# A change to a kernel

A Trainium2 kernel in raw Bass. Each change is traced through the code before it is run; then its result is given, and at the end why.

## The inputs

From the reference program:

~~~python
D_MODEL = 1024
BATCH = 1
SEQ = 256
DEPTH = 1
GRID_W = 64
CTX_LEN = 256
SSD_EXPAND = 2
D_INNER = SSD_EXPAND * D_MODEL
SSD_HEADDIM = 64
SSD_HEADS = D_INNER // SSD_HEADDIM
SSD_GROUPS = 4
SSD_STATE = 128
SSD_CONV = 5
SSD_CHUNK = 128
D_BC = SSD_GROUPS * SSD_STATE
D_XBC = D_INNER + 2 * D_BC
POOL_WINDOWS = (2, 4, 8, 16)
POOL_WIDTH = D_MODEL
POOL_GROUPS = len(POOL_WINDOWS)
POOL_GROUP_DIM = POOL_WIDTH // POOL_GROUPS
IN_SPLITS = (D_INNER, D_INNER + D_XBC, D_INNER + D_XBC + 2 * SSD_HEADS,
             D_INNER + D_XBC + 2 * SSD_HEADS + POOL_WIDTH)
IN_COLS = IN_SPLITS[-1] + 2 * D_MODEL
MOE_GROUPS = 4
MOE_EXPERTS_PER_GROUP = 8
MOE_EXPERTS = MOE_GROUPS * MOE_EXPERTS_PER_GROUP
MOE_TOP_K = 2
D_EXPERT = 512
MOE_BLOCK = 256
DEEPNORM_ALPHA = (2.0 * DEPTH) ** 0.25
DEEPNORM_BETA = (8.0 * DEPTH) ** -0.25
NORM_EPS = 1e-5
DEPTH_2 = 2
D_FF = 2816
GLA_HEADS = 4
GLA_DK = 64
GLA_DV = 128
GLA_QK = GLA_HEADS * GLA_DK
GLA_V = GLA_HEADS * GLA_DV
NA_KH = 8
def setup_inputs(seed=0):
    out = dict(first_inputs(seed))
    for name, value in second_inputs(seed + 1).items():
        if name != "x":
            out[name + "_2"] = value
    return out
def setup_inputs(seed=0):
    import zlib
    import numpy as np
    out = dict(_drawn_inputs(seed))
    spreads = {}
    factors = {'ctx': 3.426,
     'b_gate': 3.067,
     'conv_b': 5.387,
     'd_skip': 8.0,
     'b_router_group': 8.0,
     'b_router_expert': 3.37,
     'gla_wg2_b_2': 2.858,
     'gla_norm_g_2': 8.0,
     'mla_q_norm_g_2': 8.0,
     'mla_kv_norm_g_2': 8.0,
     'na_rpb_2': 5.151}
    for name, (base, spread) in spreads.items():
        noise = np.random.default_rng([zlib.crc32(name.encode()), seed]).standard_normal(out[name].shape)
        drawn = base * np.exp(spread * noise) if base else spread * noise
        out[name] = __import__('jax').numpy.asarray(drawn.astype(out[name].dtype))
    for name, factor in factors.items():
        out[name] = (out[name] * factor).astype(out[name].dtype)
    return out
~~~

## The kernel

This version passes the check below. Parts that the changes do not touch are left out, as marked.

~~~python
from contextlib import ExitStack
import concourse.bass as bass
from concourse import mybir
import numpy as np
F32 = mybir.dt.float32
F32R = mybir.dt.float32r
U32 = mybir.dt.uint32
ALU = mybir.AluOpType
ACT = mybir.ActivationFunctionType
AX = mybir.AxisListType
MUL, ADD, SUB, MIN, MAX = ALU.mult, ALU.add, ALU.subtract, ALU.min, ALU.max
ALPHA1 = 2.0 ** 0.25
# ... lines 13 to 25 left out
CST = [("ident", 128), ("triu", 128), ("tril", 128), ("rsw", 64), ("cos", 256), ("sin", 256), ("pool", 1024),
# ... lines 27 to 33 left out
def constants():
# ... lines 35 to 38 left out
    put("ident", np.eye(128, dtype=np.float32))
# ... lines 40 to 57 left out
    put("pool", np.broadcast_to(p.reshape(1, 1024), (128, 1024)))
# ... lines 59 to 69 left out
    put("iota8", np.broadcast_to(8.0 - np.arange(8, dtype=np.float32)[None], (128, 8)))
    put("iotar", np.broadcast_to(np.arange(128, dtype=np.float32)[None], (128, 128)))
# ... lines 72 to 85 left out
    def of(self, *name):
        assert not self.known or name in self.at, name
        return self.sem, self.at.get(name, 0)
# ... lines 89 to 100 left out
    def then_inc(self, sem, n):
        return self
# ... lines 103 to 105 left out
        self.e, self.K, self.seen, self.jobs, self.at, self.tick = e, K, {}, [], 0, tick
        self.enter("main")
    def wait_ge(self, sem, n):
        if n > self.seen.get(sem.name, 0):
            self.seen[sem.name] = n
            if self.e:
                self.e.wait_ge(sem, n)
# ... lines 113 to 134 left out
class Tensor(Engine):
    def __init__(self, e, K):
        super().__init__(e, K, K.pe)
        self.lo, self.hi, self.bi, self.holder = 0, 8, 0, [None] * 8
    def mm(self, o, w, x, start, stop, skip=False):
        if not self.e:
            return NOTHING
        if skip:
            return self.e.matmul(o, w, x, start=start, stop=stop, skip_group_check=True)
        return self.e.matmul(o, w, x, start=start, stop=stop)
    def tr(self, o, a):
# ... lines 146 to 148 left out
        return self.e.transpose(o, a, self.K.ident[sp:sp + q, sp:sp + q])
# ... lines 150 to 153 left out
    def warm(self, i, n):
        for _ in range(n):
            self.mm(self.K.banks[i][:, 0:128], self.K.ident[:, :], self.K.ident[:, :], True, True)
    def bank(self, *name, lo=None, hi=None):
        lo, hi = self.lo if lo is None else lo, self.hi if hi is None else hi
# ... lines 159 to 167 left out
        self.K.bank_of[name] = i
        return self.K.banks[i], held
    def weights(self, name, lead, row, kt, col, cols, split, runs=False):
        K, j = self.K, self.take()
# ... lines 172 to 177 left out
        if split:
            return j, Split(view(K.HR[:, j % NSLOT, :]), view(K.LR[:, j % NSLOT, :]))
# ... lines 180 to 185 left out
    def tt(self, o, a, b, op):
        return self.e.tensor_tensor(o, a, b, op) if self.e else NOTHING
# ... lines 188 to 207 left out
class Vector(Elementwise):
# ... lines 209 to 214 left out
    def cut(self, upto):
        K, ring = self.K, self.ring
        while self.ncut <= min(upto, len(ring.plan) - 1):
            j = self.ncut
            name, lead, row, kt, col, cols, split, runs = ring.plan[j]
            if split:
# ... lines 221 to 225 left out
                self.tt(K.LR[:, j % NSLOT, 0:n], ring.raw(j)[:, 0:n], K.HR[:, j % NSLOT, 0:n].bitcast(F32),
                        SUB).then_inc(*K.dve("lo", ring.name, j))
# ... lines 228 to 235 left out
class Scalar(Engine):
    def __init__(self, e, K):
        super().__init__(e, K, K.act)
    def act(self, o, a, f, **k):
        return self.e.activation(o, a, f, **k) if self.e else NOTHING
# ... lines 241 to 246 left out
    def cut(self, upto):
        K, ring = self.K, self.ring
        while self.ncut <= min(upto, len(ring.plan) - 1):
            j = self.ncut
            name, lead, row, kt, col, cols, split, runs = ring.plan[j]
            if split:
# ... lines 253 to 256 left out
                self.act(K.HR[:, j % NSLOT, 0:n], ring.raw(j)[:, 0:n],
# ... lines 258 to 261 left out
class Sync(Engine):
# ... lines 263 to 266 left out
    def cst(self, key, dst, rows=128, off=0, n=None):
        n = n or dict(CST)[key]
        return self.dma(dst, self.K.dram["cst"][0:rows, COFF[key] + off:COFF[key] + off + n])
    def load(self, upto):
        K, ring = self.K, self.ring
# ... lines 272 to 305 left out
        self.hi, self.lo = hi, lo
# ... lines 307 to 327 left out
def prod(T, o, w, ws, x, xs, first, last, skip=False):
# ... lines 329 to 353 left out
def linear_pe(T, K, tag, name, lead, kt, c0, nt, x, n, row=0, xk=None, bg=True, per=None, after=None, wide=1,
              begun=None):
# ... lines 356 to 417 left out
def conditioning_pe(T, K, job, s):
# ... lines 419 to 435 left out
    if s in job.turns:
# ... lines 437 to 443 left out
        for m in range(n):
            r = T.mm(turned[:, :, m, :], K.mrow[:, 128 * m:128 * m + 128],
                     K.ident[:, :].rearrange("p (q c) -> p q c", q=4)[:, :, 0:4], True, True)
# ... lines 447 to 458 left out
def conditioning_dve(V, K, job, s):
    pe, dve = K.pe, K.dve
    if s in job.turns:
        x = job.turns[s]
        rows = K.ps("turned", x.part)[:, 0:4 * x.tiles].rearrange("p (t v) -> p t v", v=4)
        V.wait_ge(*pe.of("turned", x.part))
        for t in range(0, x.tiles, 8):
            at = x.at + t
            V.stt(job.dst[:, at:at + 8, :], rows[:, t:t + 8, job.v0:job.v0 + 2], job.factors.get(at // 8, 1.0),
                  job.bias[:, at:at + 8].unsqueeze(2).broadcast_to([128, 8, 2]), MUL,
# ... lines 469 to 486 left out
def scaled_dve(V, K, tag, k, n, tmp):
    V.wait_ge(*K.act.of(tag, "hi", k))
    V.tt(K.AL[:, k * n:(k + 1) * n], tmp[:, k % 2, 0:n], K.AH[:, k * n:(k + 1) * n].bitcast(F32),
         SUB).then_inc(*K.dve(tag, "lo", k))
# ... lines 491 to 502 left out
def mean_pe(T, K, tag, x, n, bank=7):
    T.hi = 7
# ... lines 505 to 550 left out
    T.hi, T.bi = 8, 7
def norm_act(S, K, tag, x, n, eps, sq, post, meanwhile=None):
# ... lines 553 to 568 left out
def norm_dve(V, K, tag, x, n, pre, post, meanwhile=None):
    pe, dve, act = K.pe, K.dve, K.act
    V.wait_ge(*pe.of(tag, "mean"))
    for k in range(8):
        V.tt(x[:, k, :], x[:, k, :], K.ps(tag, "mean")[:, 0:n], SUB).then_inc(*dve(tag, "centred", k))
# ... lines 574 to 598 left out
    T.hi = 5
# ... lines 600 to 644 left out
def centred_dve(V, K, tag, x, n):
    def before(m):
        if m >= 5:
            V.wait_ge(*K.pe.of(tag, "mean"))
            for k in ((7, 0, 1, 2), (3, 4, 5), (6,))[m - 5]:
                V.wait_ge(*K.dve.last)
                V.tt(x[:, k, :], x[:, k, :], K.ps(tag, "mean")[:, 0:n], SUB).then_inc(*K.dve(tag, "centred", k))
# ... lines 652 to 663 left out
    T.hi, T.bi = 8, 7
# ... lines 665 to 675 left out
    S.act(row, row, ACT.Sqrt, bias=K.eps[:, eps:eps + 1]).then_inc(*act(tag, "root"))
    for k in range(8):
        post(k)
def level_dve(V, K, tag, x, n, post):
    pe, dve, act = K.pe, K.dve, K.act
    drow, row = K.stat[:, 0:n // 4], K.spread[:, 0:n // 4]
    def shifted(k):
        V.wait_ge(*pe.of(tag, "shift"))
        V.tt(x[:, k, :], x[:, k, :], K.ps(tag, "shift")[:, 0:n], SUB).then_inc(*dve(tag, "shifted", k))
# ... lines 685 to 690 left out
    V.tt(row, K.ps(tag, "var")[:, 0:n // 4], row, SUB).then_inc(*dve(tag, "var row"))
# ... lines 692 to 716 left out
class Kern:
    def __init__(self, nc, dram, out, ctx):
# ... lines 719 to 732 left out
        self.HR = sb("HR", [128, NSLOT, SLOT], F32R, halves)
# ... lines 734 to 745 left out
        self.ident = sb("ident", [128, 128], F32)
# ... lines 747 to 764 left out
        self.one, self.route = One(self), Route(self)
# ... lines 766 to 799 left out
    def counted(self):
        self.known = True
        for p in self.parts.values():
            for t in p.values():
                t.n, t.known = 0, True
def setup_sp(D, K):
    D.dma(K.vec[:, :], K.dram["vec"]).then_inc(K.loaded["first"], 16)
    D.cst("ident", K.ident[:, :]).then_inc(K.loaded["first"], 16)
    D.enter("first")
    D.load(len(D.ring.plan))
    D.enter("main")
    D.j = 0
    D.load(1)
    for half, key in ((0, "x"), (4, "x2")):
        for at, name in ((256, "xT"), (0, "ctxT")):
            D.dma(K.X[:, half:half + 4, at:at + 256],
                  K.dram[name][half * 128:half * 128 + 512].rearrange("(k p) n -> p k n",
                                                                      p=128)).then_inc(K.loaded[key], 16)
def setup_pool(G, K):
    for t, v in ((K.onesD[:, :], 1.0 / 1024), (K.ones[:, :], 1.0), (K.eps[:, 0:1], 1e-5), (K.eps[:, 1:2], 1e-6),
                 (K.eps[:, 2:3], 1e-6 / ALPHA2 ** 2), (K.pick[:, :, :], 0.0), (K.hot[:, :], 0.0)):
        G.fill(t, v).then_inc(*K.pool("constants"))
    G.wait_ge(*K.pool.last)
    for g in range(4):
        G.fill(K.pick[32 * g:32 * g + 1, g, :], 1.0).then_inc(*K.pool("constants"))
        G.wait_ge(*K.pool.last)
    G.fill(K.hot[:, 1:2], 1.0).then_inc(*K.pool("constants"))
def setup_act(S, K):
    S.wait_ge(K.loaded["first"], 32)
    S.wait_ge(*K.dve.of("cs zero"))
    for i, key in enumerate(("c", "cc", "c2", "cc2")):
        S.act(K.CS[:, :, i], K.v(key, 0, 8), ACT.Silu).then_inc(*K.act("cs"))
def setup_dve(V, K):
    dve = K.dve
    V.fill(K.CS[:, :, :], 0.0).then_inc(*dve("cs zero"))
    V.wait_ge(K.loaded["first"], 32)
    for key, n in (("b_ada", 1), ("ada_b", 2)):
        for i in range(n):
            for g in ((1, 4), (1, 4, 7))[n - 1]:
                b = K.v(key, 72 * i + 8 * g, 8)
                V.ts(b, b, 1.0, None, ADD).then_inc(*dve())
            for g, x in ({}, GATES)[n - 1].items():
                b = K.v(key, 72 * i + 8 * g, 8)
                V.ts(b, b, x, None, MUL).then_inc(*dve())
    V.wait_ge(*dve.last)
class One:
    def __init__(self, K):
        self.ctx = ExitStack()
        NAR = 19588
        late = ExitStack()
        K.sb("past", [128, 8192], F32, late)
        v8 = Split(*(K.sb(f"v8{q}", [128, 2048], F32R, late) for q in "hl"))
        late.close()
        A = Arena(K.sb("ar1", [128, NAR], F32, self.ctx), NAR)
        self.xsC, self.xsL = A.get(16, 256), A.get(16, 256)
        self.BT, self.CT = A.get(4, 512), A.get(4, 256)
        self.dtT, self.aT, self.acs = A.get(512), A.get(512), A.get(512)
        self.tokC, self.tokL, self.dtL = A.get(2, 64), A.get(2, 64), A.get(2, 64)
        self.triu, self.tril = K.X[:, 6, 0:128], K.X[:, 6, 128:256]
        base = A.at
        self.tmp = A.get(2, 512)
        self.e1, self.e2, self.e3, self.negA = A.get(512), A.get(512), A.get(512), A.get(1)
        self.pads = [A.get(2, 260) for _ in range(3)]
        self.accs = [A.get(2, 256) for _ in range(2)]
        A.at = base
        self.Bk = A.get(2, 128)
        sets = (Arena(K.whole[1][:, 0:2, :].rearrange("p i n -> p (i n)"), 2 * SLOT), A)
        self.xd, self.S0, self.CB = ([a.get(*dims) for a in sets] for dims in ((2, 2, 512), (2, 512), (2, 384)))
        self.SEG = [A.get(384) for _ in range(NB)]
        self.EC = [K.X[:, i, 0:256] for i in range(NB)]
        A.at = base
        self.gates = self.xsC
        self.u = self.BT.rearrange("p a b -> p (a b)").rearrange("p (m n) -> p m n", m=8)
        self.pc = A.get(1024)
        self.P0, self.P1 = [A.get(4, 80) for _ in range(2)], [A.get(4, 80) for _ in range(2)]
        self.df = K.X[:, :, 0:256]
        self.sil, self.sq = [A.get(256) for _ in range(2)], [A.get(256) for _ in range(2)]
        self.rz, self.merged = A.get(256), A.get(8, 256)
        self.gt = [A.get(256) for _ in range(2)]
        self.h = K.A.view(8, 512)
# ... lines 880 to 885 stand in the diff
        self.ctx.close()
    def item(self, n):
        a = n % 4
        return 2 * (n // 4) + a % 2, (a % 2) ^ (a // 2)
    def parts(self, d):
        if d == 0:
            return [(slice(0, 256), slice(0, 256), 0), (slice(128, 256), slice(256, 384), 1)]
        return [(slice(0, 128), slice(0, 128), 0), (slice(0, 256), slice(128, 384), 1)]
def xbc_sp(D, K):
    o = K.one
    D.load(D.ring.first["xbc"] + 3)
    D.wait_ge(*K.act.of("h1", "hi", 6))
    for key, dst in (("triu", o.triu), ("tril", o.tril)):
        D.cst(key, dst).then_inc(K.loaded["tri"], 16)
R64 = slice(0, 64)
def xbc_pe(T, K):
    o, pe = K.one, K.pe
    T.mark("xbc")
    linear_pe(T, K, "dt", "w_in", None, 8, 5120, 1, o.h, 512, xk=row_ready(K, "h1"), bg=False)
    linear_pe(T, K, "xbc", "w_in", None, 8, 2048, 6, o.h, 512)
    T.wait_ge(*K.dve.of("decays"))
    b, held = T.bank("tok")
    for w in held:
        T.wait_ge(*w)
    T.turn(b, [(src[0:64, s + j * 128:s + j * 128 + 128], 64 * (2 * i + j))
               for i, (src, s) in enumerate(((o.e1, 0), (o.acs, 256), (o.dtT, 256))) for j in range(2)]
           ).then_inc(*pe("tok"))
    linear_pe(T, K, "xbc2", "w_in", None, 8, 2816, 14, o.h, 512, bg=False)
    linear_pe(T, K, "xbc3", "w_in", None, 8, 4608, 4, o.hl, 256)
    pe.note("xbc end")
def conv_tiles(P):
    for m in tiles(P, 8, 6):
        yield ("xbc", m), m
    yield None, 6
    for m in tiles(P, 8, 14, bg=False):
        yield ("xbc2", m), 6 + m
    for m in tiles(P, 8, 4):
        yield ("xbc3", m), 20 + m
def xbc_act(S, K):
    o, pe, dve, act = K.one, K.pe, K.dve, K.act
    S.jobs = [K.first]
    S.enter("first")
    S.finish(K.first)
    S.enter("main")
    S.cut(0)
    S.wait_ge(*dve.of("mod", 0))
    for k in range(8):
        S.wait_ge(K.loaded["x" if k < 4 else "x2"], 32)
        if k > 1:
            S.wait_ge(*dve.of("h1", "lo", k - 2))
        S.act(o.tmp[:, k % 2, 256:512], K.X[:, k, 256:512], ACT.Identity, scale=o.sc(k, 0),
              bias=o.sh(k, 0)).then_inc(*act())
        S.wait_ge(*act.last)
        S.wait_ge(*dve.of("h1", "ctx", k))
        S.act(K.AH[:, k * 512:(k + 1) * 512], o.tmp[:, k % 2, :], ACT.Copy).then_inc(*act("h1", "hi", k))
        if k == 4:
            S.cut(1)
    S.jobs = [K.later, K.lead2]
    for _ in tiles(S, 8, 1, bg=False):
        S.wait_ge(*dve.of("dt low"))
        S.act(o.e1[R64], o.e1[R64], ACT.Exp).then_inc(*act("dt exp"))
        S.wait_ge(*dve.of("dt one"))
        S.act(o.e3[R64], o.e2[R64], ACT.Ln).then_inc(*act("dt ln"))
        S.act(o.negA[R64], K.v("alog")[R64], ACT.Exp).then_inc(*act("neg a"))
        S.cut(3)
    S.wait_ge(*dve.of("acs"))
    S.act(o.e1[0:32, 0:256], o.acs[0:32, 0:256], ACT.Exp, bias=o.acs[0:32, 255:256],
# ... lines 953 to 958 stand in the diff
        if m < 16:
            S.act(o.xsC[:, m, :], a[:, 0, :], ACT.Silu).then_inc(*act())
            S.act(o.xsL[:, m, :], a[:, 1, :], ACT.Silu).then_inc(*act("silu", m))
        elif m < 20:
            S.act(o.BT[:, m - 16, :].rearrange("p (s n) -> p s n", s=2), a[:, :, :],
                  ACT.Silu).then_inc(*act("silu", m))
        else:
            S.act(o.CT[:, m - 20, :], a[:, 1, :], ACT.Silu).then_inc(*act("silu", m))
    for name, m in conv_tiles(S):
        if name is None:
            continue
        p, a = o.pads[m % 3], o.accs[m % 2]
        lat = m >= 20
        sl, n = (slice(1, 2), 1) if lat else (slice(0, 2), 2)
        src = K.ps(*name)[:, 0:256 * n].rearrange("p (s n) -> p s n", s=n)
        S.wait_ge(*pe.of(*name))
        if m > 2:
            S.wait_ge(*dve.of("conv", m - 3))
        else:
            S.wait_ge(*K.pool.of("pads"))
        S.act(p[:, sl, 2:258], src, ACT.Copy).then_inc(*act("padded", m))
        K.free(act, *name)
        S.wait_ge(*act.last)
        if m > 1:
            S.wait_ge(*act.of("silu", m - 2))
        S.act(a[:, sl, :], p[:, sl, 0:256], ACT.Identity, scale=K.v("conv_w", m),
              bias=K.v("conv_b", m)).then_inc(*act("tap", m))
        if m:
            silu(m - 1)
    silu(23)
    act.note("xbc end")
def xbc_dve(V, K):
    o, pe, dve, act = K.one, K.pe, K.dve, K.act
    V.jobs = [K.first]
    V.enter("first")
    V.finish(K.first)
    V.enter("main")
    V.cut(0)
    V.wait_ge(*dve.of("mod", 0))
    def context(k):
        V.wait_ge(K.loaded["x" if k < 4 else "x2"], 32)
        if k > 1:
            V.wait_ge(*act.of("h1", "hi", k - 2))
            V.wait_ge(*dve.of("h1", "lo", k - 2))
        V.ts(o.tmp[:, k % 2, 0:256], K.X[:, k, 0:256], o.sc(k, 1), o.sh(k, 1), MUL, ADD).then_inc(*dve("h1", "ctx", k))
    context(0)
    for k in range(8):
        if k < 7:
            context(k + 1)
        scaled_dve(V, K, "h1", k, 512, o.tmp)
        if k == 5:
            V.cut(1)
    V.jobs = [K.later, K.lead2]
    dtT, aT, acs, e1, e2, e3, r = o.dtT, o.aT, o.acs, o.e1, o.e2, o.e3, R64
    for _ in tiles(V, 8, 1, bg=False):
        V.wait_ge(*pe.of("dt", 0))
        V.ts(dtT[r], K.ps("dt", 0)[r, 0:512], K.v("dtb")[r], None, ADD).then_inc(*dve())
        K.free(dve, "dt", 0)
        V.wait_ge(*dve.last)
        V.stt(e1[r], dtT[r], -1.0, dtT[r], MUL, MIN).then_inc(*dve("dt low"))
        V.wait_ge(*act.of("dt exp"))
        V.ts(e2[r], e1[r], 1.0, None, ADD).then_inc(*dve("dt one"))
        V.wait_ge(*dve.last)
        V.stt(aT[r], e2[r], -1.0, e1[r], ADD, SUB).then_inc(*dve())
        V.cut(3)
        V.wait_ge(*act.of("dt ln"))
        V.wait_ge(*dve.last)
        V.tt(e3[r], e3[r], aT[r], SUB).then_inc(*dve())
        V.wait_ge(*dve.last)
        V.stt(dtT[r], dtT[r], 0.0, e3[r], MAX, ADD).then_inc(*dve())
        V.wait_ge(*act.of("neg a"))
        V.ts(o.negA[r], o.negA[r], -1.0, None, MUL).then_inc(*dve())
        V.wait_ge(*dve.last)
        V.ts(aT[r], dtT[r], o.negA[r], None, MUL).then_inc(*dve())
        V.wait_ge(*dve.last)
        for s in (0, 256):
            V.scan(acs[0:32, s:s + 256], K.ones[0:32, 0:256], aT[0:32, s:s + 256]).then_inc(*dve())
            V.scan(acs[32:64, s:s + 256][:, ::-1], K.ones[32:64, 0:256],
# ... lines 1037 to 1042 stand in the diff
            for i, dst in enumerate((o.tokC, o.tokL, o.dtL)):
                V.cp(dst, K.ps("tok")[:, 128 * i:128 * i + 128].rearrange("p (j c) -> p j c", j=2)).then_inc(*dve())
            K.free(dve, "tok")
            continue
        p, a = o.pads[m % 3], o.accs[m % 2]
        sl = slice(1, 2) if m >= 20 else slice(0, 2)
        V.wait_ge(*act.of("tap", m))
        for i in range(1, 5):
            V.stt(a[:, sl, :], p[:, sl, i:i + 256], K.v("conv_w", 24 * i + m), a[:, sl, :], MUL,
                  ADD).then_inc(*dve("conv", m))
            V.wait_ge(*dve.last)
    dve.note("xbc end")
def xbc_pool(G, K):
    for p in K.one.pads:
        G.fill(p[:, :, 0:2], 0.0).then_inc(*K.pool())
        G.fill(p[:, :, 258:260], 0.0).then_inc(*K.pool("pads"))
class Ahead:
    def __init__(self, q):
        self.g, self.r = (q - 2) // 8 + 1, (q - 2) % 8
        self.on = q >= 2 and self.g < 4
def ssd_pe(T, K):
    o, pe, dve, act, pool = K.one, K.pe, K.dve, K.act, K.pool
    meet(T, K, "xbc end", dve, act)
    def held_bank(i, *key):
        b, held = T.hold(i, *key) if i else T.bank(*key)
        for w in held:
            T.wait_ge(*w)
        return b
    def context(g, j):
        T.turn(held_bank(5, "xc", g, j), [(o.xsC[:, 4 * g + q, j * 128:j * 128 + 128], 128 * q) for q in range(4)]
               ).then_inc(*pe("xc", g, j))
    def latents(g, j):
        T.turn(held_bank(5, "xl", g, j), [(o.xsL[:, 4 * g + q, j * 128:j * 128 + 128], 128 * q) for q in range(4)]
               ).then_inc(*pe("xl", g, j))
    def keys(g):
        T.turn(held_bank(0, "bk", g), [(o.BT[:, g, j * 128:j * 128 + 128], 128 * j) for j in range(2)]
               ).then_inc(*pe("bk", g))
    def pairs(g):
        b = held_bank(5, "cb", g)
        for j in range(2):
            r = T.mm(b[:, 256 * j:256 * j + 256], o.BT[:, g, 256 + j * 128:384 + j * 128], o.CT[:, g, :], True, True)
        r.then_inc(*pe("cb", g))
    def state(g, d):
        T.wait_ge(*dve.of("xdc", g))
        T.wait_ge(*act.of("bk", g))
        b = held_bank(5, "s0", g, d)
        for j in range(2):
            r = T.mm(b[:, :], o.Bk[:, j, :], o.xd[g % 2][:, d, j, :], j == 0, j == 1)
        r.then_inc(*pe("s0", g, d))
    def products(n):
        g, todo = n // 16, []
        T.wait_ge(*dve.of("xdl", g))
        T.wait_ge(*act.of("s0", g))
        for x in (n, n + 1):
            hh, d = o.item(x)
            T.wait_ge(*(dve if d == 0 else pool).of("seg", x))
            T.wait_ge(*pool.of("ec", x))
            c = (hh % 8) * 64
            seg, late = o.SEG[x % NB], slice(128, 256)
            early = slice(0, 128)
            parts = [(slice(0, 256), seg[:, 0:256]), (late, seg[:, 256:384])] if d == 0 else \
                [(early, seg[:, 0:128]), (slice(0, 256), seg[:, 128:384])]
            todo.append((hh % 2, [(slice(0, 256), o.S0[g % 2][:, d, c:c + 64], o.EC[x % NB])] + [
                (cols, o.xd[g % 2][:, d, j, c:c + 64], w) for j, (cols, w) in enumerate(parts)]))
        if n % 4 == 0:
            held_bank(6 + n // 4 % 2, "y", n // 4)
        y = K.ps("y", n // 4)
        for k in range(3):
            for x, (half, mms) in enumerate(todo):
                cols, w, moving = mms[k]
                r = T.mm(y[64 * half:64 * half + 64, cols], w, moving, n % 4 == 0 and k == 0, n % 4 == 2 and k == 2)
                if k == 2:
                    r.then_inc(*pe("products", n + x))
    T.hi = 5
    keys(0)
    context(0, 0)
    T.step()
    context(0, 1)
    pairs(0)
    for d in range(2):
        state(0, d)
# ... lines 1124 to 1129 stand in the diff
            bs = [held_bank(0, "decay", x) for x in (n, n + 1)]
# ... lines 1131 to 1138 stand in the diff
        if ahead.on:
            g, r = ahead.g, ahead.r
            if r < 2:
                context(g, r)
            elif r == 2:
                pairs(g)
            elif r == 3:
                keys(g)
            elif r < 6:
                state(g, r - 4)
            else:
                latents(g, r - 6)
    T.hi = 8
    pe.note("ssd end")
def ssd_act(S, K):
    o, pe, dve, act = K.one, K.pe, K.dve, K.act
    def keys(g):
        S.wait_ge(*pe.of("bk", g))
        if g:
            S.wait_ge(*pe.of("s0", g - 1, 1))
        S.act(o.Bk, K.ps("bk", g)[:, 0:256].rearrange("p (j c) -> p j c", j=2), ACT.Copy).then_inc(*act("bk", g))
        K.free(act, "bk", g)
    def state(g, d):
        S.wait_ge(*pe.of("s0", g, d))
        if g > 1:
            S.wait_ge(*pe.of("products", 16 * g - 17))
        S.act(o.S0[g % 2][:, d, :], K.ps("s0", g, d)[:, :], ACT.Copy).then_inc(*act("s0", g))
        K.free(act, "s0", g, d)
    keys(0)
    S.step()
    for d in range(2):
        state(0, d)
    S.step()
    for q in range(32 + LAG):
        n, ahead = 2 * q, Ahead(q)
        for x in (n, n + 1) if q < 32 else ():
            S.wait_ge(*pe.of("decay", x))
            if x >= NB:
                S.wait_ge(*pe.of("products", x - NB))
            S.act(o.EC[x % NB], K.ps("decay", x)[:, 0:256], ACT.Exp).then_inc(*act("ec", x))
            K.free(act, "decay", x)
        for x in (n - 2, n - 1) if 1 <= q <= 32 else ():
            S.wait_ge(*dve.of("diff", x))
            S.act(o.SEG[x % NB], o.SEG[x % NB], ACT.Exp).then_inc(*act("seg", x))
        S.step(q % 2)
        if ahead.on and ahead.r == 3:
            keys(ahead.g)
        if ahead.on and 4 <= ahead.r < 6:
            state(ahead.g, ahead.r - 4)
    act.note("ssd end")
def ssd_dve(V, K):
    o, pe, dve, act = K.one, K.pe, K.dve, K.act
    V.wait_ge(K.loaded["tri"], 32)
    def scaled(key, tok, done, g, j):
        V.wait_ge(*pe.of(key, g, j))
        src = K.ps(key, g, j)[:, :].rearrange("p (h c) -> p h c", h=8)
        for d in range(2):
            by = tok[:, j, 32 * d + 8 * g:32 * d + 8 * g + 8].unsqueeze(2).broadcast_to([128, 8, 64])
            V.tt(o.xd[g % 2][:, d, j, :].rearrange("p (h c) -> p h c", h=8), src, by, MUL).then_inc(*dve(done, g))
        K.free(dve, key, g, j)
    def context(g, j):
        if g > 1:
            V.wait_ge(*pe.of("products", 16 * g - 17))
        scaled("xc", o.tokC, "xdc", g, j)
    def latents(g, j):
        V.wait_ge(*pe.of("s0", g, 1))
        scaled("xl", o.dtL, "xdl", g, j)
    def pairs(g, j):
        V.wait_ge(*pe.of("cb", g))
        b, c = K.ps("cb", g)[:, 256 * j:256 * j + 256], o.CB[g % 2]
        if j == 0:
            V.tt(c[:, 0, 0:128], b[:, 0:128], o.triu, MUL).then_inc(*dve())
            V.cp(c[:, 0, 128:256], b[:, 128:256]).then_inc(*dve())
            V.tt(c[:, 1, 0:128], b[:, 0:128], o.tril, MUL).then_inc(*dve())
        else:
            V.tt(c[:, 0, 256:384], b[:, 128:256], o.triu, MUL).then_inc(*dve())
            V.cp(c[:, 1, 128:256], b[:, 0:128]).then_inc(*dve())
            V.tt(c[:, 1, 256:384], b[:, 128:256], o.tril, MUL).then_inc(*dve("cb", g))
            K.free(dve, "cb", g)
    V.wait_ge(*dve.of("xbc end"))
    context(0, 0)
    V.step()
    context(0, 1)
    for j in range(2):
        pairs(0, j)
    latents(0, 0)
    V.step()
    latents(0, 1)
    for q in range(32 + LAG):
        n, ahead = 2 * q, Ahead(q)
        for x in (n, n + 1) if q < 32 else ():
            hh, d = o.item(x)
            V.wait_ge(*act.of("ec", x))
            if x >= NB:
                V.wait_ge(*pe.of("products", x - NB))
            for src, dst, j in o.parts(d):
                V.ts(o.SEG[x % NB][:, dst], K.ps("decay", x)[:, src],
                     o.tokL[:, j, 32 * d + hh:32 * d + hh + 1], 0.0, SUB, MIN).then_inc(*dve("diff", x))
            K.free(dve, "decay", x)
        for x in (n - 2, n - 1) if 1 <= q <= 32 else ():
            if o.item(x)[1] == 0:
                V.wait_ge(*act.of("seg", x))
                V.wait_ge(*dve.of("cb", x // 16))
                V.tt(o.SEG[x % NB], o.SEG[x % NB], o.CB[x // 16 % 2][:, 0, :], MUL).then_inc(*dve("seg", x))
        V.step(q % 2)
        if ahead.on:
            g, r = ahead.g, ahead.r
            if r < 2:
                context(g, r)
            elif r < 4:
                pairs(g, r - 2)
            elif r >= 6:
                latents(g, r - 6)
        if q > LAG and (q - LAG) % 2 == 1:
            m = (n - 2 * LAG) // 4
            V.wait_ge(*pe.of("products", 4 * m + 3))
            V.stt(o.xsL[:, m, :], o.xsL[:, m, :], K.v("dskip", m), K.ps("y", m)[:, 0:256], MUL,
                  ADD).then_inc(*dve("y", m))
            K.free(dve, "y", m)
    dve.note("ssd end")
def ssd_pool(G, K):
    o, act, pool = K.one, K.act, K.pool
    meet(G, K, "xbc end", K.pe, K.act)
    for q in range(33):
        n = 2 * q
        for x in (n, n + 1) if q < 32 else ():
            G.wait_ge(*act.of("ec", x))
            G.tt(o.EC[x % NB], o.EC[x % NB], o.CT[:, x // 16, :], MUL).then_inc(*pool("ec", x))
        for x in (n - 2, n - 1) if q else ():
            if K.one.item(x)[1] == 1:
                G.wait_ge(*act.of("seg", x))
                G.wait_ge(*K.dve.of("cb", x // 16))
                G.tt(o.SEG[x % NB], o.SEG[x % NB], o.CB[x // 16 % 2][:, 1, :], MUL).then_inc(*pool("seg", x))
    pool.note("ssd end")
def merge_sp(D, K):
    meet(D, K, "ssd end")
    D.cst("pool", K.one.pc).then_inc(K.loaded["pool"], 16)
def merge_pe(T, K):
    o, pe, dve, act, pool = K.one, K.pe, K.dve, K.act, K.pool
    T.mark("merge")
    meet(T, K, "ssd end")
    linear_pe(T, K, "u", "w_in", None, 8, 5184, 8, o.hl, 256)
    T.hi = 7
    ssq, held = T.hold(7, "ssq")
    for w in held:
        T.wait_ge(*w)
    def square_sum(m):
        T.wait_ge(*act.of("ysq", m))
        sums_pe(T, K, ssq, o.sq[m % 2], 256, m == 0, m == 15).then_inc(*pe("ssq", m))
    linear_pe(T, K, "z", "w_in", None, 8, 0, 16, o.hl, 256, after=lambda m: square_sum(m - 1) if m else None)
    square_sum(15)
    T.hi = 8
    linear_pe(T, K, "mgate", "w_in", None, 8, 6208, 16, o.hl, 256)
    pe.note("h1 read")
    b, held = T.bank("rz")
    for w in held:
        T.wait_ge(*w)
    T.wait_ge(*dve.of("rz row"))
    spread_pe(T, K, b, K.stat, 256).then_inc(*pe("rz"))
    j, w = T.weights("pool_rows", None, 0, 8, 0, 256, False)
    T.wait_ge(*T.ring.landed(j))
    T.wait_ge(*pool.of("df"))
    for g in range(4):
        b, held = T.bank("yp", g)
        for h in held:
            T.wait_ge(*h)
        for i in range(2):
            for k in range(2):
# ... lines 1307 to 1313 left out
    linear_pe(T, K, "yb", "w_branch_b", None, 8, 0, 8, o.v8, 256,
              xk=lambda k: [act.of("v8", k), dve.of("v8", k)])
    T.finish(K.later)
    T.finish(K.lead2)
    T.lo = 0
# ... lines 1319 to 1321 left out
def merge_act(S, K):
    o, pe, dve, act, pool = K.one, K.pe, K.dve, K.act, K.pool
# ... lines 1324 to 1353 left out
    for m in range(8):
        S.wait_ge(*pe.of("yp", m // 2))
        S.act(o.v8.hi[:, m, :], K.ps("yp", m // 2)[:, m % 2 * 256:m % 2 * 256 + 256], ACT.Copy,
              scale=K.v("pscale", m)).then_inc(*act("v8", m))
# ... lines 1358 to 1371 left out
def merge_dve(V, K):
    o, pe, dve, act, pool = K.one, K.pe, K.dve, K.act, K.pool
# ... lines 1374 to 1384 left out
    for m in range(16):
        V.wait_ge(*act.of("yv", m))
        V.stt(o.yv.lo[:, m, :], o.xsL[:, m, :], K.v("ng", m), o.yv.hi[:, m, :].bitcast(F32), MUL,
              SUB).then_inc(*dve("yv", m))
    for m in range(8):
        V.wait_ge(*act.of("v8", m | 1))
        V.stt(o.v8.lo[:, m, :], K.ps("yp", m // 2)[:, m % 2 * 256:m % 2 * 256 + 256], K.v("pscale", m),
              o.v8.hi[:, m, :].bitcast(F32), MUL, SUB).then_inc(*dve("v8", m))
# ... lines 1393 to 1399 left out
    def merged_split(m):
        V.wait_ge(*act.of("vm", m))
        V.tt(o.vm.lo[:, m, :], o.merged[:, m, :], o.vm.hi[:, m, :].bitcast(F32), SUB).then_inc(*dve("vm", m))
# ... lines 1403 to 1417 left out
def merge_pool(G, K):
    o, dve, act, pool = K.one, K.dve, K.act, K.pool
# ... lines 1420 to 1429 left out
    for m in range(8):
# ... lines 1431 to 1443 left out
        else:
# ... lines 1445 to 1447 left out
            then(G.cp(a[:, 1:4, c], a[:, 0:1, c].broadcast_to([128, 3, 64])))
# ... lines 1449 to 1460 left out
        then(G.tt(d, d, uu, SUB))
# ... lines 1462 to 1543 left out
def route_act(S, K):
# ... lines 1545 to 1554 left out
    for q in range(2):
        for j in range(2):
            S.wait_ge(*K.pe.of("htk", j, q))
            S.act(K.few.rows(K.few.HTK.hi, j, q), K.few.turned(j, q), ACT.Copy).then_inc(*act("htk", j, q))
# ... lines 1559 to 1563 left out
def route_dve(V, K):
# ... lines 1565 to 1574 left out
    def over(x, n):
        return x.broadcast_to([128, 2, n])
    def first_of(x, n, out, m):
# ... lines 1578 to 1580 left out
        then(V.tt(k, out, o.iota[:, 0:n].unsqueeze(1).broadcast_to([128, 2, n]), MUL))
# ... lines 1582 to 1586 left out
    then(V.tt(o.ex, L, over(o.mx, 4), SUB), "group")
    groups = o.oh.unsqueeze(3).broadcast_to([128, 2, 4, 8])
# ... lines 1589 to 1593 left out
    then(V.tt(o.w0, o.m2, o.m1, SUB), "second")
# ... lines 1595 to 1604 left out
    for out, x in ((o.MK, o.o1), (o.WT, o.t8)):
        V.tt(out.rearrange("p j (g e) -> p j g e", g=4), x.unsqueeze(2).broadcast_to([128, 2, 4, 8]), groups,
             MUL).then_inc(*dve())
    V.wait_ge(K.loaded["sel"], 16)
    V.tt(o.bsel, o.bsel, K.ident[:, :], SUB).then_inc(*dve("mask"))
# ... lines 1610 to 1645 left out
def join(T, K):
    T.mm(K.banks[0][:, 0:32], K.ident[:, :], K.ones[:, 0:32], True, True).then_inc(K.joined, 1)
# ... lines 1648 to 1655 left out
class Every:
    def __init__(self, K):
# ... lines 1658 to 1664 left out
        self.v8 = K.A.view(8, 256)
# ... lines 1666 to 1675 left out
def every_pe(T, K):
    o, r, pe, dve, act = K.every, K.route, K.pe, K.dve, K.act
    early_landed(T, K)
    T.lo, T.hi, T.holder = 0, 4, [None] * 8
# ... lines 1680 to 1682 left out
    for e in range(0, 32, 2):
# ... lines 1684 to 1686 left out
        for i in range(2):
            m = T.mm(b[:, 256 * i:256 * i + 256], K.ident[0:32, e + i:e + i + 1].broadcast_to([32, 128]),
# ... lines 1689 to 1706 left out
    for e in range(32):
        for p in range(2):
# ... lines 1709 to 1713 left out
            for i in range(2):
# ... lines 1715 to 1718 left out
                for k in range(8):
                    x = prod(T, b[:, 0:256], w, (slice(None), k, slice(i * 128, i * 128 + 128)), o.v8,
# ... lines 1721 to 1724 left out
            for i in range(2):
                for k in range(8):
                    x = prod(T, bs[i][:, 256:512], w, (slice(None), k, slice(i * 128, i * 128 + 128)), o.v8,
# ... lines 1728 to 1736 left out
    T.lo, T.hi, T.holder = 0, 8, [None] * 8
def every_act(S, K):
    o, r, pe, dve, act = K.every, K.route, K.pe, K.dve, K.act
    early_landed(S, K)
    for m in range(8):
        S.act(o.v8.hi[:, m, :], r.h32[:, m, :], ACT.Copy).then_inc(*act("ht"))
# ... lines 1743 to 1770 left out
def every_dve(V, K):
    o, r, pe, dve, act, pool = K.every, K.route, K.pe, K.dve, K.act, K.pool
    early_landed(V, K)
    for m in range(8):
        V.wait_ge(*act.of("ht", m))
        V.tt(o.v8.lo[:, m, :], r.h32[:, m, :], o.v8.hi[:, m, :].bitcast(F32), SUB).then_inc(*dve("ht"))
# ... lines 1777 to 1779 left out
    for e in range(32):
        for p in range(2):
            V.take()
            V.take()
            for i in range(2):
# ... lines 1785 to 1793 left out
                V.tt(o.EL[e % 2][:, m, :], o.pr[q], o.EH[e % 2][:, m, :].bitcast(F32), SUB).then_inc(*dve("lo", n))
# ... lines 1795 to 1810 left out
class Few:
# ... lines 1812 to 1831 left out
    def rows(self, x, j, q):
# ... lines 1833 to 1835 left out
    def low_rows(self, V, j, q):
        return V.tt(self.rows(self.HTK.lo, j, q), self.turned(j, q), self.rows(self.HTK.hi.bitcast(F32), j, q), SUB)
# ... lines 1838 to 1862 left out
def few_pe(T, K):
    o, r, pe, dve, act = K.few, K.route, K.pe, K.dve, K.act
    T.holder = [None] * 8
# ... lines 1866 to 1892 left out
    for what, p in few_steps():
# ... lines 1894 to 1935 left out
        elif what == "down":
# ... lines 1937 to 1939 left out
            def rows(half, s):
# ... lines 1941 to 1948 left out
            for half, s in ((0, 0), (0, 1), (1, 0), (1, 1)) if p < 15 else ((0, 0), (1, 0), (0, 1), (1, 1)):
                if p == 15:
                    T.warm(0, 3)
                m = rows(half, s)
# ... lines 1953 to 1960 left out
    T.holder = [None] * 8
# ... lines 1962 to 1998 left out
def few_dve(V, K):
    o, r, pe, dve, act = K.few, K.route, K.pe, K.dve, K.act
    def selected(g):
        if g > 1:
            V.wait_ge(*pe.of("select", 2 * g - 3))
        for j in range(2):
            V.tt(o.SEL[g % 2][:, j, :, :], o.iotar.unsqueeze(1).broadcast_to([128, 4, 64]),
                 r.pos[:, j, 4 * g:4 * g + 4].unsqueeze(2).broadcast_to([128, 4, 64]),
# ... lines 2007 to 2014 left out
    V.tt(o.WHL[:, :, :, 1], r.WT, o.WHL[:, :, :, 0].bitcast(F32), SUB).then_inc(*dve("whl"))
# ... lines 2016 to 2019 left out
    for what, p in few_steps():
# ... lines 2021 to 2041 left out
        elif what == "down":
            for half in range(2):
                n = slice(512 * half, 512 * half + 512)
                V.wait_ge(*act.of("ye", p, half))
                V.stt(o.YE.lo[:, n], K.ps("ye", p, half)[:, :], o.wsum[:, p:p + 1], o.YE.hi[:, n].bitcast(F32), MUL,
                      SUB).then_inc(*dve("ye", p, half))
                K.free(dve, "ye", p, half)
def few_pool(G, K):
    o = K.few
    def which(p):
        if p > 1:
            G.wait_ge(*K.pe.of("select", p - 2))
        G.cp(o.which[p % 2][:, :].rearrange("t (e c) -> t e c", e=2),
             K.ident[:, 2 * p:2 * p + 2].unsqueeze(2).broadcast_to([128, 2, 64])).then_inc(*K.pool("which", p))
# ... lines 2056 to 2063 left out
    T.holder = [None] * 8
    for i in range(4):
        T.hold(4 + i, "moe", i)
    T.bi = 4
    T.warm(0, 6)
    after = mean_pe(T, K, "out2", o.XL, 256, bank=3)
# ... lines 2070 to 2090 left out
def after_dve(V, K):
# ... lines 2092 to 2099 left out
    def context(k):
        at = slice(k * 512, k * 512 + 256)
        V.wait_ge(*act.of("f1i0h", 1, k))
        V.tt(K.AL[:, at], o.h32[:, k, :], K.AH[:, at].bitcast(F32), SUB).then_inc(*dve("f1i0h", 1, k))
# ... lines 2104 to 2107 left out
    def latents(k):
        at = slice(k * 512 + 256, k * 512 + 512)
        V.wait_ge(*act.of("f1i0h", "hi", k))
        V.tt(K.AL[:, at], K.tmp2[:, k % 2, :], K.AH[:, at].bitcast(F32), SUB).then_inc(*dve("f1i0h", "lo", k))
# ... lines 2112 to 2163 left out
def aside_mod(V, K, g):
    bias, dst = K.v("ada_b", 72 * g.layer, 72), K.mod2[g.layer]
    rows = K.ps("aside turned", g.i)[:, 0:16 * g.count].rearrange("p (t v) -> p t v", v=4)
    V.wait_ge(*K.pe.of("aside turned", g.i))
    for t in range(0, 4 * g.count, 8):
        at = g.at + t
        V.stt(dst[:, at:at + 8, :], rows[:, t:t + 8, 0:2], GATES.get(at // 8, 1.0),
              bias[:, at:at + 8].unsqueeze(2).broadcast_to([128, 8, 2]), MUL, ADD).then_inc(*K.dve("aside mod", g.i))
# ... lines 2172 to 2191 left out
def aside_turn(T, K, g):
# ... lines 2193 to 2195 left out
    for m in range(g.count):
        r = T.mm(b[:, 16 * m:16 * m + 16].rearrange("p (q v) -> p q v", q=4), K.mrow[:, 128 * m:128 * m + 128],
                 K.ident[:, :].rearrange("p (q c) -> p q c", q=4)[:, :, 0:4], True, True)
# ... lines 2199 to 2278 left out
        linear_pe(T, K, down, f.wout, f.l, cnt, 0, 8, f.B, n, row=first * 128, bg=False,
                  xk=lambda k: [act.of(tag, "hi", first + k), dve.of(tag, "lo", first + k)],
                  after=centred_pe(T, K, down, f.X, n, f.sq) if first else lambda m: aside("down", m))
# ... lines 2282 to 2304 left out
        before = centred_act(S, K, down, f.X, n, f.sq)
# ... lines 2306 to 2311 left out
def ffn_dve(V, K, f):
# ... lines 2313 to 2318 left out
    for p, (first, cnt, down) in enumerate(f.passes):
        for m in range(first, first + cnt):
# ... lines 2321 to 2331 left out
            V.tt(f.B.lo[:, m - first, 0:n], f.pr[:, i, 0:n], f.B.hi[:, m - first, 0:n].bitcast(F32),
                 SUB).then_inc(*dve(tag, "lo", m))
# ... lines 2334 to 2336 left out
        before = centred_dve(V, K, down, f.X, n)
# ... lines 2338 to 2349 left out
def token_rows_pe(T, K, tag, name, c0, ncol, h, after=None):
# ... lines 2351 to 2353 left out
        for tt in range(4):
# ... lines 2355 to 2367 left out
def token_rows_act(S, K, tag, ncol, dst, after=None):
    for a in range(0, ncol, 256):
        S.take()
        for tt in range(4):
# ... lines 2372 to 2380 left out
class Even:
# ... lines 2382 to 2421 left out
        self.before = [{1: 0, 2: 1, 3: 2}, {0: 0, 3: 1, 2: 2}]
# ... lines 2423 to 2427 left out
    def level(self, n):
        w = 1 << n
        k, q, f, b = (self.halves(x, w) for x in (self.F[n % 3][:, 0], self.F[n % 3][:, 1], *self.bs))
        ahead, behind = (x.broadcast_to([128, 512 // w, w]) for x in (f[:, :, 0, w - 1:w], b[:, :, 1, 0:1]))
# ... lines 2432 to 2444 left out
def gla_pe(T, K):
# ... lines 2446 to 2451 left out
    def decay(n):
# ... lines 2453 to 2460 left out
    for n in range(4):
        decay(n)
# ... lines 2463 to 2514 left out
        for tt in range(4):
# ... lines 2516 to 2550 left out
def gla_act(S, K):
    o, pe, dve, act, pool = K.even, K.pe, K.dve, K.act, K.pool
    meet(S, K, "f1i0 end")
    def decay(n):
        e3 = o.F[0][:, 0, 0, :]
        S.wait_ge(*dve.of("decay low", n))
        S.act(o.e1, o.e1, ACT.Exp).then_inc(*act("decay exp", n))
        S.wait_ge(*dve.of("decay one", n))
        S.act(e3, o.e2, ACT.Ln).then_inc(*act("decay ln", n))
# ... lines 2560 to 2570 left out
    decay(0)
    decay(1)
    for m in tiles(S, 8, 2):
        pass
    decay(2)
    for m in tiles(S, 8, 2):
        pass
    decay(3)
# ... lines 2579 to 2667 left out
def gla_dve(V, K):
# ... lines 2669 to 2673 left out
    def decay(n):
# ... lines 2675 to 2679 left out
        then(V.stt(e1, z, -1.0, z, MUL, MIN), "decay low", n)
        V.wait_ge(*act.of("decay exp", n))
        then(V.ts(e2, e1, 1.0, None, ADD), "decay one", n)
        V.stt(less, e2, -1.0, e1, ADD, SUB).then_inc(*dve())
        V.ts(z, z, 0.0, 0.0625, MIN, MUL).then_inc(*dve())
        V.wait_ge(*dve.last)
        V.wait_ge(*act.of("decay ln", n))
        then(V.tt(e3, e3, less, SUB))
        then(V.stt(z, e3, -0.0625, z, MUL, ADD))
        for tt in range(4):
# ... lines 2690 to 2697 left out
    for n in range(4):
        decay(n)
# ... lines 2700 to 2725 left out
    def referred(n):
# ... lines 2727 to 2729 left out
        V.tt(k[:, :, 0, :], ahead, f[:, :, 0, :], SUB).then_inc(*dve())
        V.tt(k[:, :, 1, :], behind, b[:, :, 1, :], SUB).then_inc(*dve("kref", n))
        V.tt(q[:, :, 0, :], b[:, :, 0, :], behind, SUB).then_inc(*dve("qref", n))
# ... lines 2733 to 2736 left out
    def kept(n):
        mk = o.glam[:, n % 7:n % 7 + 1, :]
        for p in range(2):
# ... lines 2740 to 2742 left out
            if n < 0:
                V.tt(o.near[p], at, mk.broadcast_to([128, 8, 64]), MUL).then_inc(*dve("kept", n))
            else:
                V.put(o.near[p], mk.bitcast(U32).broadcast_to([128, 8, 64]), at).then_inc(*dve("kept", n))
# ... lines 2747 to 2784 left out
        V.cp(o.oT[:, hd, :], K.ps("read", hd)[:, :]).then_inc(*dve("o", hd))
# ... lines 2786 to 2817 left out
def gla_pool(G, K):
# ... lines 2819 to 2821 left out
    def referred(n):
# ... lines 2823 to 2825 left out
        G.tt(q[:, :, 1, :], f[:, :, 1, :], ahead, SUB).then_inc(*pool("qref", n))
# ... lines 2827 to 2856 left out
        for tt in range(4):
# ... lines 2858 to 2905 left out
    T.lo = 0
# ... lines 2907 to 2952 left out
    before = centred_act(S, K, "eout", K.X, 512, o.sq)
# ... lines 2954 to 2957 left out
def latent_dve(V, K):
# ... lines 2959 to 2979 left out
    def split(m, src):
        V.wait_ge(*act.of("mixed", "hi", m))
        V.tt(o.h.lo[:, m, :], src, o.h.hi[:, m, :].bitcast(F32), SUB).then_inc(*dve("mixed", "lo", m))
# ... lines 2983 to 3009 left out
    before = centred_dve(V, K, "eout", K.X, 512)
# ... lines 3011 to 3018 left out
class Odd:
    def __init__(self, K):
# ... lines 3021 to 3030 left out
        self.h, self.v8 = K.A.view(8, 512), K.A.view(8, 256)
# ... lines 3032 to 3045 left out
def odd_pe(T, K):
# ... lines 3047 to 3071 left out
    nout = rows_pe(T, K, "nout", "nwo", 8, o.v8, 256, row_ready(K, "near"), (2, 3))
# ... lines 3073 to 3096 left out
    T.lo = 0
    linear_pe(T, K, "nout", "nwo", None, 8, 0, 8, o.v8, 256, begun=nout,
# ... lines 3099 to 3101 left out
def odd_act(S, K):
# ... lines 3103 to 3131 left out
    for n in range(39):
# ... lines 3133 to 3136 left out
        if n >= 8 and n % 4 == 0:
            m = n // 4 - 2
            S.wait_ge(*pe.of("nval", m))
            S.act(o.v8.hi[:, m, :], K.ps("nval", m)[:, 0:256], ACT.Copy).then_inc(*act("near", "hi", m))
    before = centred_act(S, K, "nout", o.XL, 256, o.sq)
# ... lines 3142 to 3145 left out
def odd_dve(V, K):
# ... lines 3147 to 3151 left out
    V.ts(o.minus, K.ident[:, :], -1.0, None, MUL).then_inc(*dve("minus"))
# ... lines 3153 to 3157 left out
    for n in range(39):
# ... lines 3159 to 3164 left out
        if n >= 9 and n % 4 == 1:
# ... lines 3166 to 3168 left out
            V.tt(o.v8.lo[:, m, :], K.ps("nval", m)[:, 0:256], o.v8.hi[:, m, :].bitcast(F32),
                 SUB).then_inc(*dve("near", "lo", m))
# ... lines 3171 to 3177 left out
    before = centred_dve(V, K, "nout", o.XL, 256)
# ... lines 3179 to 3184 left out
def odd_pool(G, K):
# ... lines 3186 to 3188 left out
    for hd in range(16):
        x = o.TT[:, hd, :].rearrange("p (m c) -> p m c", m=6)
        G.tt(x, x, o.nm.unsqueeze(1).broadcast_to([128, 6, 64]), ADD).then_inc(*K.pool("bias"))
# ... lines 3192 to 3215 left out
    T.lo, T.jobs = 1, [K.first]
# ... lines 3217 to 3219 left out
    T.jobs = [K.later, K.lead2]
# ... lines 3221 to 3284 left out
        K = Kern(nc, dram, out, ctx)
# ... lines 3286 to 3368 left out
~~~

## The check

Each version is built for the chip and then run in the instruction-level simulator with its race detector on. The run must end, and the outputs must be finite and agree with the reference within bounds. A version can fail by a data race, a semaphore race, a deadlock, NaN or inf, wrong values, a read of memory that it has not written, or a refusal by the build. The simulator fills memory that was never written with NaN and refuses most reads of bytes that still belong to an earlier tile. The race detector takes semaphore waits and drains, with what follows from them, as order. Queue order serves between TensorE's matmuls and transposes, except in the row-tile case below; on another engine it does not order a compute instruction's write after an earlier compute instruction's read, whatever the distance. It also counts as data races, when nothing orders them, two engines on one PSUM bank and 32-partition quadrant, reads included; two matmuls from different row tiles of one tiling mode into one bank and quadrant; and two Pool instructions in which different Q7 cores both read or both write the same 16 partitions, the cores being counted from each operand's start partition. A wait on an engine's compute instruction covers its earlier compute instructions. Most reads of SBUF or PSUM bytes last written under another tensor's name are refused, padding included.

## Change 1, to the kernel above

~~~diff
--- before.py
+++ after.py
@@ -880,6 +880,7 @@
         self.hl = self.h.late(256)
         self.yv, self.vm = K.A.view(16, 256), K.A.view(8, 256)
         self.v8 = v8.view(8, 256)
+        self.acH, self.acL, self.one_hot = v8.hi[0:64, 0:256], v8.lo[0:64, 0:256], v8.hi[0:64, 256:320]
         self.XL = K.X[:, :, 256:512]
         mod = K.mod1
         self.sc, self.sh = lambda k, v: mod[:, 8 + k, v:v + 1], lambda k, v: mod[:, k, v:v + 1]
@@ -953,6 +954,8 @@
           scale=-1.0).then_inc(*act("tail"))
     S.act(o.e1[32:64, 0:256], o.acs[32:64, 0:256], ACT.Exp, bias=o.acs[32:64, 0:1],
           scale=-1.0).then_inc(*act("tail"))
+    S.act(o.acH, o.acs[R64, 256:512], ACT.Copy).then_inc(*act("acs hi"))
+    S.act(o.one_hot, K.ident[R64, 0:64], ACT.Copy).then_inc(*act("acs hi"))
     def silu(m):
         a = o.accs[m % 2]
         S.wait_ge(*dve.of("conv", m))
@@ -1037,6 +1040,8 @@
                    aT[32:64, s:s + 256][:, ::-1]).then_inc(*dve("acs"))
         V.wait_ge(*act.of("tail"))
         V.tt(e1[r, 0:256], e1[r, 0:256], dtT[r, 0:256], MUL).then_inc(*dve("decays"))
+        V.wait_ge(*act.of("acs hi"))
+        V.tt(o.acL, acs[r, 256:512], o.acH.bitcast(F32), SUB).then_inc(*dve("acs lo"))
     for name, m in conv_tiles(V):
         if name is None:
             V.wait_ge(*pe.of("tok"))
@@ -1124,6 +1129,8 @@
     latents(0, 0)
     T.step()
     latents(0, 1)
+    T.wait_ge(*act.of("acs hi"))
+    T.wait_ge(*dve.of("acs lo"))
     for q in range(32 + LAG):
         n, ahead = 2 * q, Ahead(q)
         if q < 32:
@@ -1131,8 +1138,9 @@
             for x, b in zip((n, n + 1), bs):
                 hh, d = o.item(x)
                 rows = slice(32 * d, 32 * d + 32)
-                T.mm(b[:, 0:256], K.ident[rows, 32 * d + hh:32 * d + hh + 1].broadcast_to([32, 128]),
-                     o.acs[rows, 256:512], True, True).then_inc(*pe("decay", x))
+                one = o.one_hot[rows, 32 * d + hh:32 * d + hh + 1].broadcast_to([32, 128])
+                T.mm(b[:, 0:256], one, o.acH[rows, :], True, False)
+                T.mm(b[:, 0:256], one, o.acL[rows, :], False, True).then_inc(*pe("decay", x))
         T.step(q % 2)
         if q >= LAG:
             products(n - 2 * LAG)
~~~

### Trace

1. The diff, hunk by hunk.
 - `One.__init__`: names `acH = v8.hi[0:64, 0:256]`, `acL = v8.lo[0:64, 0:256]`, `one_hot = v8.hi[0:64, 256:320]`.
 - `xbc_act`: two Copy activations write `acH` and `one_hot` after the "tail" Exps, signalling act "acs hi".
 - `xbc_dve`: waits "acs hi" and writes `acL = acs - acH`, signalling dve "acs lo".
 - `ssd_pe` before the loop: waits on both.
 - `ssd_pe` loop: one fp32 matmul per item x becomes two F32R matmuls into `b[:, 0:256]`; only the second increments "decay".

2. Waits. ACT reaches the copies after `S.wait_ge(*dve.of("acs"))` and its two tail Exps. DVE waits "tail", multiplies `e1`, then waits "acs hi". Does ACT need "acs lo" or a "conv" before the copies? No: its next conv wait is inside `silu`, reached after both copies are issued. DVE's conv loop starts after `acL`. No cycle forms here.

3. Matmul pair. For x=0, d=0: rows 0:32, stationary `one_hot[0:32, hh]` broadcast to [32,128], moving `acH[0:32, :]`, 256 columns, `start=True, stop=False`; then `acL`, `False, True`. Both share one row tile and one bank, so queue order serves. For d=1, rows 32:64 start at 32 on both operands, and column 32+hh of the identity has its 1 in row 32+hh. The 256 fp32 columns take 1 KiB of a 2 KiB bank. By the Trainium skill's PSUM page, the first matmul clears the has_written bits and overwrites, and the second adds. The arithmetic closes if the operands survive.

4. Where do the operands live? `late` holds `past` [128, 8192] F32, then two `v8` halves of 2048 F32R. `late.close()` releases them, and only then is `ar1` of 19588 floats allocated in `self.ctx`. With allocation by nested contexts, `ar1` begins where `past` began: v8.hi covers arena floats 8192..10239, v8.lo covers 10240..12287.

5. Arena contents from 0: `xsC` 16*256 = 4096, so 0..4095; `xsL` 4096..8191; `BT` 4*512 = 2048, so 8192..10239; `CT` 4*256 = 1024, so 10240..11263; `dtT` 11264..11775; `aT` 11776..12287. `past` is exactly the size of xsC plus xsL, so v8.hi lies on `BT`, and v8.lo on `CT`, `dtT` and `aT`. In merge this suits: v8 is written from "yp", late in the phase. In xbc and ssd, `BT` and `CT` are live.

6. Does anything write those floats between the copies and the decay matmuls? `acH` is 8192..8447 and `one_hot` 8448..8511, partitions 0:64. `silu(16)` writes `o.BT[:, m - 16, :]` = `BT[:, 0, :]`, 8192..8703, all partitions: both are overwritten. `acL` is 10240..10495; `silu(20)` writes `o.CT[:, 0, :]`, the same floats. Conv tiles m=0..15 go to xsC/xsL and leave them alone; 16 and 20 do not.

7. Is the overwrite a race first? `silu(16)` waits dve "conv" 16, which follows `acL` on DVE and so covers DVE's read of `acH` and write of `acL`; DVE's own "acs hi" wait covers ACT's earlier copies. `silu(20)` waits "conv" 20 likewise. On PE, `meet(T, K, "xbc end", dve, act)` stands before the ssd matmuls, and the new waits add nothing later. Thus every overwrite is ordered ahead of the decay reads; the detector has no complaint in these lines.

8. DVE's `acL` read of `acH` comes before `silu(16)`, so the bytes still carry the v8 name and the data is right. `acL` itself goes to floats of `CT[:, 0]` not yet written, and does not reach `dtT` at 11264, so "tok" and "dtL" stay good.

9. First decay, q=0, x=0: `T.mm(b[:, 0:256], one, o.acH[rows, :], ...)` reads 8192..8447 and the 1-wide column in 8448..8511 through the v8h tensor. Those bytes were last written by `silu(16)` as `ar1`. The check refuses most reads of bytes last written under another tensor's name. Before it, `keys(0)`, `context` and `pairs(0)` read `BT` and `CT` under `ar1`, their last writer, so they pass.

10. Weighing. Without the name rule the decays would be products of silu outputs, hence wrong; with it the refusal at x=0 comes earlier and on every schedule. The F32R broadcast stationary is a lesser doubt that the Trainium skill does not settle. The forecast is a refused read of another tensor's data.

Verdict before the run: it reads memory that it has not written, or goes out of bounds (chance of passing: 4 in 100).

### Result

The version read memory that it had not written, or went out of bounds.

~~~text
RuntimeError: Attempt to read data for sbuf tensor v8h (id: 31) accessed memory that's potentially conflicting with
  - ar1 (line 788, 
~~~

## Trying a fix

Step 9 found this fault: the message's v8h is the tensor behind `acH` and `one_hot`, and its ar1 is the arena whose `BT` overwrote them. The repair must find F32R bytes idle until the last decay; `aT` and the front of `dtT` supply them inside v8.lo.

~~~diff
--- before.py
+++ after.py
@@ -881,5 +881,5 @@
         self.yv, self.vm = K.A.view(16, 256), K.A.view(8, 256)
         self.v8 = v8.view(8, 256)
-        self.acH, self.acL, self.one_hot = v8.hi[0:64, 0:256], v8.lo[0:64, 0:256], v8.hi[0:64, 256:320]
+        self.acH, self.acL, self.one_hot = v8.lo[0:64, 1536:1792], v8.lo[0:64, 1792:2048], v8.lo[0:64, 1024:1088]
         self.XL = K.X[:, :, 256:512]
         mod = K.mod1
@@ -956,4 +956,5 @@
           scale=-1.0).then_inc(*act("tail"))
     S.act(o.acH, o.acs[R64, 256:512], ACT.Copy).then_inc(*act("acs hi"))
+    S.wait_ge(*dve.of("decays"))
     S.act(o.one_hot, K.ident[R64, 0:64], ACT.Copy).then_inc(*act("acs hi"))
     def silu(m):
~~~

`acH` and `acL` now fill `aT`, dead after the scans that "acs" covers; `one_hot` takes `dtT[:, 0:64]`, dead after "decays", which the new wait covers. The "tok" turn reads only `dtT` from column 256, so no later ar1 read or write meets these bytes before merge. DVE issues "decays" before waiting "acs hi", so no cycle forms. The remaining risks are the inferred allocation offsets and the F32R matmul with a broadcast stationary operand, which the first fault hid; a pass is likelier than not. Chance of passing: 77 in 100.

The patched version passed the check.

The pass confirms that the new bytes keep their data and name until the last decay, and bears out the offsets that rested on the left-out allocator and `Arena`; the patched version was not run on a chip. It cures the fault, and the whole change stays. It gives up an overlap: ACT now waits for "decays" before `one_hot` and its conv tiles. The wait of `acL` for `one_hot`, whose bytes its subtraction does not read, was already in change 1.

## Why change 1 failed

The deciding rule is the check's own: most reads of bytes last written under another tensor's name are refused, these matmul operands' among them. Before the change, `BT` and `CT` were read in ssd only under the arena's name, and the `v8` overlay was first written in merge, after the meeting at "ssd end". A chip would be harmed too (not run): by the code's order, the decays would be formed from silu outputs.

The trace in hindsight. The forecast was right. Steps 4 to 6 decided it: the overlay of `v8` on `BT`, and `silu(16)` landing on `acH` and `one_hot`. Step 9 has one slip: "`keys(0)`, `context` and `pairs(0)` read `BT` and `CT`"; `context` reads `o.xsC`. Nothing turns on it. Step 4 rested on the left-out allocator, and step 5 on the left-out `Arena`; the results support the overlap. Step 10 also named wrong values beneath the refusal; the patched version has neither fault, with its operands on `aT` and the front of `dtT`. The pass also settles for the simulator the doubt about an F32R broadcast stationary, which the patch keeps.

To carry over. When a change borrows a buffer that overlays an arena, lay out both in floats and check whether any arena tensor is written over the borrowed bytes between their new write and their last new read, and whether the new write lands on arena bytes that are still to be read.
